# A change to a kernel

A Trainium2 kernel in Tile for eight cores. Each change is traced through the code before it is run; then its result is given, and at the end why.

## The inputs

From the reference program:

~~~python
D_MODEL = 2048
BATCH = 1
SEQ = 256
DEPTH = 1
CHUNK = 64
HEAD_DIM = 128
N_MIX_HEADS = D_MODEL // HEAD_DIM
SB_HEADS = N_MIX_HEADS // 2
RET_HEADS = N_MIX_HEADS - SB_HEADS
SB_WIDTH = SB_HEADS * HEAD_DIM
RET_WIDTH = RET_HEADS * HEAD_DIM
MIX_WIDTH = SB_WIDTH + RET_WIDTH
IN_WIDTH = 3 * SB_WIDTH + 4 * RET_WIDTH
Q_BLOCK = 128
ROPE_THETA = 10000.0
PEER_HEADS = 8
PEER_KEYS = 128
PEER_EXPERTS = PEER_KEYS * PEER_KEYS
PEER_KEY_DIM = 256
PEER_HALF = PEER_KEY_DIM // 2
PEER_TOPK = 16
PEER_TOKEN_BLOCK = 128
LN_EPS = 1e-5
NORM_EPS = 1e-6
DEEPNORM_ALPHA = (2.0 * DEPTH) ** 0.25
DEEPNORM_BETA = (8.0 * DEPTH) ** -0.25
kernel_name = 'hybrid_sb_retention_peer_block'
_drawn_inputs = setup_float32
def setup_float32(seed: int = 0) -> dict:
    key = jax.random.key(0)
    ks = jax.random.split(key, 14)
    f32 = jnp.float32
    def nrm(k, shape, scale):
        return scale * jax.random.normal(k, shape, f32)
    return {
        'x': jax.random.normal(ks[0], (BATCH, SEQ, D_MODEL), f32),
        'w_in': nrm(ks[1], (DEPTH, D_MODEL, IN_WIDTH), D_MODEL ** -0.5),
        'sb_norm_w': 1.0 + nrm(ks[2], (DEPTH, SB_WIDTH), 0.02),
        'ret_norm_w': 1.0 + nrm(ks[3], (DEPTH, RET_WIDTH), 0.02),
        'w_out': nrm(ks[4], (DEPTH, MIX_WIDTH, D_MODEL), DEEPNORM_BETA * MIX_WIDTH ** -0.5),
        'ln1_w': 1.0 + nrm(ks[5], (DEPTH, D_MODEL), 0.02),
        'ln1_b': nrm(ks[6], (DEPTH, D_MODEL), 0.02),
        'w_pq': nrm(ks[7], (DEPTH, D_MODEL, PEER_HEADS * PEER_KEY_DIM), D_MODEL ** -0.5),
        'sub_keys': nrm(ks[8], (DEPTH, PEER_HEADS, 2, PEER_KEYS, PEER_HALF), PEER_HALF ** -0.5),
        'expert_u': nrm(ks[9], (DEPTH, PEER_EXPERTS, D_MODEL), D_MODEL ** -0.5),
        'expert_v': nrm(ks[10], (DEPTH, PEER_EXPERTS, D_MODEL), DEEPNORM_BETA),
        'ln2_w': 1.0 + nrm(ks[11], (DEPTH, D_MODEL), 0.02),
        'ln2_b': nrm(ks[12], (DEPTH, D_MODEL), 0.02),
    }
def setup_float32(seed=0):
    import zlib
    import numpy as np
    out = dict(_drawn_inputs(seed))
    spreads = {}
    factors = {'ret_norm_w': 3.145, 'ln2_w': 8.46, 'ln2_b': 8.457, 'sb_norm_w': 2.842}
    for name, (base, spread) in spreads.items():
        noise = np.random.default_rng([zlib.crc32(name.encode()), seed]).standard_normal(out[name].shape)
        drawn = base * np.exp(spread * noise) if base else spread * noise
        out[name] = __import__('jax').numpy.asarray(drawn.astype(out[name].dtype))
    for name, factor in factors.items():
        out[name] = (out[name] * factor).astype(out[name].dtype)
    return out
def setup_inputs():
    return {k: jnp.asarray(v).astype(jnp.bfloat16) for k, v in setup_float32(0).items()}
~~~

## The kernel

This version passes the check below.

~~~python
import math
from contextlib import ExitStack
import ml_dtypes
import numpy as np
import concourse.bass as bass
import concourse.tile as tile
from concourse import masks, mybir
BF = mybir.dt.bfloat16
F32 = mybir.dt.float32
U32 = mybir.dt.uint32
HF = mybir.dt.float16
ACT = mybir.ActivationFunctionType
OP = mybir.AluOpType
ALL = ("core_a", "core_b", "hbm")
GROUPS = [list(range(8))]
ALPHA = 2.0 ** 0.25
SCALE = 128.0 ** -0.5
LN_EPS = 1e-5
NORM_EPS = 1e-6
def input_shard_spec():
    return {
        "w_out": (None, None, ALL),
        "w_pq": (None, None, ALL),
        "sb_norm_w": (None, ALL),
        "ret_norm_w": (None, ALL),
        "ln1_w": (None, ALL),
        "ln1_b": (None, ALL),
        "sub_keys": (None, ALL, None, None, None),
        "expert_u": (None, ALL, None),
        "expert_v": (None, ALL, None),
    }
def _tables():
    inv = 10000.0 ** (-np.arange(0, 128, 2, dtype=np.float64) / 128)
    ang = np.arange(256)[None, :] * np.concatenate([inv, inv])[:, None]
    cs = np.concatenate([np.cos(ang), np.sin(ang)], 1)
    i = np.arange(256)
    dec = np.zeros((8, 128, 384))
    for h in range(8):
        lg = math.log1p(-(2.0 ** (-5.0 - h)))
        d = np.exp(lg * np.abs(i[:, None] - i[None, :])) * ((i[:, None] // 64) <= (i[None, :] // 64))
        dec[h, :, 0:256] = d[0:128]
        dec[h, :, 256:384] = d[128:256, 128:256]
    qs = np.ones((8, 128, 1))
    qs[1] = SCALE
    qs[5] = SCALE
    p = np.arange(128)
    tok = p // 8
    blk = (tok[:, None] == tok[None, :]) / 2048.0
    row = p % 8
    sel = (np.arange(8)[:, None] == row[None, :]).astype(np.float64)
    bf = ml_dtypes.bfloat16
    return cs.astype(bf), dec.reshape(1024, 384).astype(bf), qs.reshape(1024, 1).astype(np.float32), blk.astype(np.float32), sel.astype(bf)
def kernel(tc, ins, outs):
    nc = tc.nc
    pid = nc.partition_id()
    cs_d, dec_d, qs_d, blk_d, sel_d = (nc.inline_tensor(a, name=n) for a, n in zip(_tables(), ("cstab", "dectab", "qstab", "blktab", "seltab")))
    with ExitStack() as es:
        _build(tc, nc, pid, ins, outs, es, cs_d, dec_d, qs_d, blk_d, sel_d)
def _build(tc, nc, pid, ins, outs, es, cs_d, dec_d, qs_d, blk_d, sel_d):
    x = ins["x"][0]
    w_in = ins["w_in"][0].rearrange("(k p) c -> p k c", p=128)
    w_out = ins["w_out"][0].rearrange("(k p) c -> p k c", p=128)
    w_pq = ins["w_pq"][0].rearrange("(k p) c -> p k c", p=128)
    eu = ins["expert_u"][0].rearrange("(n p) d -> p n d", p=128)
    ev = ins["expert_v"][0].rearrange("(n p) d -> p n d", p=128)
    out = outs[0][0]
    V, S, G, P = nc.vector, nc.scalar, nc.gpsimd, nc.tensor
    C = es.enter_context(tc.sbuf_pool(name="consts", bufs=1))
    M = es.enter_context(tc.sbuf_pool(name="arena", bufs=1))
    PT = es.enter_context(tc.psum_pool(name="pt", bufs=2))
    PA = es.enter_context(tc.psum_pool(name="pa", bufs=6))
    def mm(o, l, r, start=False, stop=True):
        return P.matmul(o, lhsT=l, rhs=r, start=start, stop=stop, skip_group_check=True)
    def pa():
        return PA.tile([128, 512], F32, name="acc")
    def sync_after(ins_, other):
        tc.add_manual_dep(ins_.ins, other.ins.name, mybir.DependencyInfo(mybir.DependencyClass.Sync, mybir.DependencyReason.DATA), reason="gate")
    class Region:
        def __init__(self, lo, hi):
            self.cur, self.hi = lo * 1024, hi * 1024
        def tile(self, shape, dt, name):
            n = int(np.prod(shape[1:])) * (4 if dt in (F32, U32) else 2)
            n = (n + 31) // 32 * 32
            assert self.cur + n <= self.hi, (name, self.cur, n, self.hi)
            t_ = M.tile(shape, dt, name=name, offset=self.cur)
            self.cur += n
            return t_
    uT = C.tile([128, 16, 2048], BF, name="uT")
    x1T = C.tile([128, 8, 2, 256], HF, name="x1T")
    Gt = C.tile([128, 16, 256], BF, name="Gt")
    ident = C.tile([128, 128], BF, name="ident")
    identh = C.tile([128, 128], HF, name="identh")
    trineg = C.tile([128, 128], HF, name="trineg")
    negones = C.tile([128, 128], HF, name="negones")
    o128 = C.tile([128, 128], BF, name="o128")
    o2048 = C.tile([128, 1], BF, name="o2048")
    rot = C.tile([128, 128], BF, name="rot")
    negmask = C.tile([128, 128], BF, name="negmask")
    cen = C.tile([128, 128], BF, name="cen")
    iota2 = C.tile([128, 256], BF, name="iota2")
    cs = C.tile([128, 512], BF, name="cs")
    dec = C.tile([128, 384], BF, name="dec")
    qs = C.tile([128, 1], F32, name="qs")
    nw = C.tile([128, 8], BF, name="nw")
    skn = C.tile([128, 2, 128], BF, name="skn")
    skT = C.tile([128, 2, 128], BF, name="skT")
    w2r = C.tile([128, 2, 256], F32, name="w2r")
    xres = C.tile([128, 2, 256], BF, name="xres")
    epsn = C.tile([128, 1], F32, name="epsn")
    epsl = C.tile([128, 1], F32, name="epsl")
    ebase = C.tile([128, 1], F32, name="ebase")
    ones8 = C.tile([8, 128], F32, name="ones8")
    blk = C.tile([128, 128], F32, name="blk")
    sel = C.tile([8, 128], BF, name="sel")
    w2b = C.tile([8, 2, 256], BF, name="w2b")
    win = Region(0, 32).tile([128, 16, 1024], BF, "win")
    xs = Region(32, 40).tile([128, 2, 2048], BF, "xs")
    xT = Region(40, 48).tile([128, 16, 256], BF, "xT")
    wo = Region(48, 56).tile([128, 16, 256], BF, "wo")
    wp = Region(56, 64).tile([128, 16, 256], BF, "wp")
    uslot = [72, 104, 108] + [4 * i for i in range(8)] + [72] + [4 * i for i in range(4)]
    ust = [Region(o, o + 4) for o in uslot]
    masks.make_identity(nc, ident[:])
    V.tensor_copy(identh[:], ident[:])
    V.memset(epsn[:], NORM_EPS)
    V.memset(epsl[:], LN_EPS)
    V.memset(ebase[:], math.e)
    V.memset(ones8[:], 1.0)
    V.memset(o128[:], 1.0 / 128)
    V.memset(o2048[:], 1.0 / 2048)
    V.memset(negones[:], -1.0)
    V.tensor_scalar(cen[:], ident[:], -1.0 / 128, None, op0=OP.add)
    G.memset(trineg[:], -1.0)
    G.affine_select(out=trineg[:], in_=trineg[:], compare_op=OP.is_ge, fill=0.0, base=0, pattern=[[-1, 128]], channel_multiplier=1)
    G.memset(negmask[:], -30000.0)
    G.affine_select(out=negmask[:], in_=negmask[:], compare_op=OP.is_ge, fill=0.0, base=0, pattern=[[-1, 128]], channel_multiplier=1)
    G.memset(rot[:], 0.0)
    G.affine_select(out=rot[:], in_=rot[:], compare_op=OP.not_equal, fill=-1.0, base=-64, pattern=[[-1, 128]], channel_multiplier=1)
    G.affine_select(out=rot[:], in_=rot[:], compare_op=OP.not_equal, fill=1.0, base=64, pattern=[[-1, 128]], channel_multiplier=1)
    G.iota(iota2[:].rearrange("p (i b) -> p i b", b=2), pattern=[[1, 128], [0, 2]], base=0, channel_multiplier=0, allow_small_or_imprecise_dtypes=True)
    S.preload_act_table_set("natural_log_exp_and_others")
    ms = es.enter_context(tc.manual_schedule(engines={mybir.EngineType.PE, mybir.EngineType.Activation, mybir.EngineType.DVE, mybir.EngineType.SP}))
    mcol = ((pid + 6) % 7) * 1024
    xv = x.rearrange("(a p) d -> p a d", p=128)
    for what in ("x0", "w0", "x1", "w1", "w2", "x2", "w3", "w4", "x3", "w5", "w6", "w7"):
        q = int(what[1])
        if what[0] == "x":
            nc.sync.dma_start(out=xs[:, :, q * 512 : (q + 1) * 512], in_=xv[:, :, q * 512 : (q + 1) * 512])
        else:
            nc.sync.dma_start(out=win[:, 2 * q : 2 * q + 2, :], in_=w_in[:, 2 * q : 2 * q + 2, bass.ds(mcol, 1024)])
    nc.sync.dma_start(out=qs[:], in_=qs_d[bass.ds(pid * 128, 128), :])
    nc.sync.dma_start(out=cs[:], in_=cs_d[:, :])
    nc.sync.dma_start(out=dec[:], in_=dec_d[bass.ds(pid * 128, 128), :])
    nc.sync.dma_start(out=nw[:, 0:1], in_=ins["sb_norm_w"].rearrange("o p -> p o"))
    nc.sync.dma_start(out=nw[:, 1:2], in_=ins["ret_norm_w"].rearrange("o p -> p o"))
    nc.sync.dma_start(out=nw[:, 2:4], in_=ins["ln1_w"].rearrange("o (j p) -> p (o j)", p=128))
    nc.sync.dma_start(out=nw[:, 4:6], in_=ins["ln1_b"].rearrange("o (j p) -> p (o j)", p=128))
    us = [None] * 16
    bulk = []
    def load(o, i, after=None, depth=99):
        d = nc.sync.dma_start(out=o, in_=i)
        if after is not None:
            sync_after(d, after)
        if len(bulk) >= depth:
            sync_after(d, bulk[-depth])
        bulk.append(d)
    def load_u(i, **kw):
        us[i] = ust[i].tile([128, 2048], BF, f"us{i}")
        load(us[i][:], eu[:, i, :], **kw)
    for i in range(3):
        load_u(i)
    def evac(i, o, a):
        if i % 2 == 0:
            return V.tensor_copy(o, a)
        return S.copy(o, a)
    def warm(n):
        pt = PT.tile([128, 8, 128], BF, name="tr")
        for j in range(n):
            P.transpose(pt[:, j % 8, :], ident[:], ident[:])
    def x_chunk(c):
        pt = PT.tile([128, 4, 2, 128], BF, name="tr")
        for kk in range(4):
            for tt in range(2):
                k = c * 4 + kk
                P.transpose(pt[:, kk, tt, :], xs[:, tt, k * 128 : (k + 1) * 128], ident[:])
        evac(c, xT[:, c * 4 : c * 4 + 4, :], pt[:].rearrange("p k a t -> p k (a t)"))
    pp = [pa() for _ in range(4)]
    def proj(c):
        for k in range(4 * c, 4 * c + 4):
            for i in range(8):
                mm(pp[i // 2][:, (i % 2) * 256 : (i % 2 + 1) * 256], win[:, k, i * 128 : (i + 1) * 128], xT[:, k, :], start=(k == 0 and i % 2 == 0), stop=(k == 15))
    warm(28)
    x_chunk(0)
    x_chunk(1)
    proj(0)
    x_chunk(2)
    proj(1)
    x_chunk(3)
    proj(2)
    proj(3)
    Ap = Region(76, 104)
    Rp = Region(104, 115)
    Qp = Region(64, 72)
    snd = Ap.tile([128, 8, 256], BF, "snd")
    rcv = Ap.tile([128, 8, 256], BF, "rcv")
    for i in range(4):
        o = snd[:, 2 * i : 2 * i + 2, :]
        a = pp[i][:].rearrange("p (a t) -> p a t", a=2)
        if i % 2 == 0:
            V.tensor_scalar(o, a, qs[:, 0:1], None, op0=OP.mult)
        else:
            pe_ = S.activation(o, a, ACT.Copy, scale=qs[:, 0:1])
    def exch(dst, src, **kw):
        with tc.collective(replica_groups=GROUPS, shared_outs=[dst], sems=1) as cc:
            (r,) = cc.sems
            cc.remote_dma_broadcast_einops(dst, src, remote_sem=r, **kw)
            cc.wait_inc(r, 16, acquire=[dst])
    units = iter([(i, hb) for i in range(16) for hb in range(2)])
    def fill(n, eng=None):
        for _ in range(n):
            u = next(units, None)
            if u is None:
                return
            i, hb = u
            pt = PT.tile([128, 8, 128], BF, name="tr")
            for j in range(8):
                k = hb * 8 + j
                P.transpose(pt[:, j, :], us[i][:, k * 128 : (k + 1) * 128], ident[:])
            evac(hb if eng is None else eng, uT[:, hb * 8 : (hb + 1) * 8, i * 128 : (i + 1) * 128], pt[:])
    exch(rcv[:], snd[:], rearrange="R p S f -> S p R f")
    load_u(3, after=pe_)
    load(wo[:], w_out)
    load_u(4)
    load_u(5)
    fill(4)
    qT, kT, vT, rqT, rkT, rvT, rgT = (rcv[:, m + 1, :] for m in range(7))
    mxA = Region(64, 72)
    mixs = Ap.tile([128, 2, 256], HF, "mixs")
    z = pa()
    mm(z[:, 0:256], kT[:, 0:128], qT, start=True)
    mm(z[:, 256:384], kT[:, 128:256], qT[:, 128:256])
    mm(z[:, 0:128], ident[:], negmask[:])
    mm(z[:, 256:384], ident[:], negmask[:])
    pr = pa()
    rqk = rcv[:, 4:6, :]
    mm(pr[:], rot[:], rqk, start=True)
    pv = pa()
    for kt in range(2):
        mm(pv[:, kt * 128 : (kt + 1) * 128], vT[:, kt * 128 : (kt + 1) * 128], ident[:], start=(kt == 0))
    for kt in range(2):
        mm(pv[:, 256 + kt * 128 : 256 + (kt + 1) * 128], rvT[:, kt * 128 : (kt + 1) * 128], cen[:])
    ab = Ap.tile([128, 384], F32, "ab")
    gs = Ap.tile([128, 256], F32, "gs")
    S.activation(ab[:], z[:, 0:384], ACT.Abs)
    S.activation(ab[:], ab[:], ACT.Exp, scale=-1.0)
    S.activation(ab[:], ab[:], ACT.Ln, bias=1.0)
    S.activation(gs[:], rgT, ACT.Exp, scale=-1.0)
    S.activation(gs[:], gs[:], ACT.Ln, bias=1.0)
    S.activation(gs[:], gs[:], ACT.Exp, scale=-1.0)
    r1 = Ap.tile([128, 2, 256], F32, "r1")
    r2 = Ap.tile([128, 2, 256], F32, "r2")
    rr = Ap.tile([128, 2, 256], BF, "rr")
    V.tensor_tensor(r1[:], rqk, cs[:, 0:256].unsqueeze(1).to_broadcast([128, 2, 256]), op=OP.mult)
    V.tensor_tensor(r2[:], pr[:].rearrange("p (a t) -> p a t", a=2), cs[:, 256:512].unsqueeze(1).to_broadcast([128, 2, 256]), op=OP.mult)
    V.tensor_tensor(rr[:], r1[:], r2[:], op=OP.add)
    sp = Ap.tile([128, 384], HF, "sp")
    V.scalar_tensor_tensor(sp[:], z[:, 0:384], 0.0, ab[:], op0=OP.max, op1=OP.add)
    vv = Ap.tile([128, 512], BF, "vv")
    V.tensor_copy(vv[:], pv[:])
    ps = pa()
    mm(ps[:, 0:256], rr[:, 1, 0:128], rr[:, 0, :], start=True)
    mm(ps[:, 256:384], rr[:, 1, 128:256], rr[:, 0, 128:256])
    mm(z[:, 0:256], trineg[:], sp[:, 0:256])
    mm(z[:, 128:256], negones[:], sp[:, 256:384])
    mm(z[:, 256:384], trineg[:], sp[:, 256:384])
    aT = Ap.tile([128, 384], BF, "aT")
    S.activation(aT[:], z[:, 0:384], ACT.Exp)
    sT = Ap.tile([128, 384], BF, "sT")
    V.tensor_tensor(sT[:], ps[:, 0:384], dec[:], op=OP.mult)
    pso, pro = pa(), pa()
    mm(pro[:, 0:256], vv[:, 256:384], sT[:, 0:256], start=True)
    mm(pro[:, 128:256], vv[:, 384:512], sT[:, 256:384])
    mm(pso[:, 0:256], vv[:, 0:128], aT[:, 0:256], start=True)
    mm(pso[:, 128:256], vv[:, 128:256], aT[:, 256:384])
    sq = Ap.tile([128, 512], BF, "sq")
    S.activation(sq[:, 256:512], pro[:, 0:256], ACT.Square)
    S.activation(sq[:, 0:256], pso[:, 0:256], ACT.Square)
    V.tensor_tensor(gs[:], rgT, gs[:], op=OP.mult)
    V.scalar_tensor_tensor(gs[:], gs[:], nw[:, 1:2], pro[:, 0:256], op0=OP.mult, op1=OP.mult)
    pn = [pa(), pa()]
    rs = Ap.tile([128, 512], F32, "rs")
    mxr = mxA.tile([128, 8, 256], HF, "mxr")
    mxs = mxA.tile([128, 8, 256], HF, "mxs")
    with tc.collective(replica_groups=GROUPS, shared_outs=[mxr[:], mxs[:]], sems=2) as cc:
        for h, dst in ((1, mxr), (0, mxs)):
            c = slice(h * 256, (h + 1) * 256)
            mm(pn[h][:, 0:256], o128[:], sq[:, c], start=True)
            S.activation(rs[:, c], pn[h][:, 0:256], ACT.Ln, bias=epsn[:])
            g0 = S.activation(rs[:, c], rs[:, c], ACT.Exp, scale=-0.5)
            if h:
                V.tensor_tensor(mixs[:, 1, :], gs[:], rs[:, c], op=OP.mult)
            else:
                V.scalar_tensor_tensor(mixs[:, 0, :], pso[:, 0:256], nw[:, 0:1], rs[:, c], op0=OP.mult, op1=OP.mult)
            cc.remote_dma_broadcast_einops(dst[:], mixs[:, h, :], remote_sem=cc.sems[1 - h], repeat="R p f -> S p R f")
        cc.wait_inc(cc.sems[0], 16, acquire=[mxr[:]])
        cc.wait_inc(cc.sems[1], 16, acquire=[mxs[:]])
    load_u(6, after=g0)
    load_u(7)
    load(wp[:], w_pq)
    fill(4)
    Lp = Region(76, 96)
    y = Lp.tile([128, 2, 256], F32, "y")
    yb = Lp.tile([128, 2, 256], BF, "yb")
    ysq = Lp.tile([128, 2, 256], BF, "ysq")
    py = [pa(), pa()]
    for j in range(2):
        for k in range(8):
            mm(py[j][:, 0:256], wo[:, k + 8, j * 128 : (j + 1) * 128], mxr[:, k, :], start=(k == 0), stop=False)
    fill(2)
    for j in range(2):
        for k in range(8):
            mm(py[j][:, 0:256], wo[:, k, j * 128 : (j + 1) * 128], mxs[:, k, :], stop=(k == 7))
        V.scalar_tensor_tensor(y[:, j, :], xT[:, bass.ds(pid * 2 + j, 1), :].rearrange("p a t -> p (a t)"), ALPHA, py[j][:, 0:256], op0=OP.mult, op1=OP.add)
        S.activation(ysq[:, j, :], y[:, j, :], ACT.Square)
        V.tensor_copy(yb[:, j, :], y[:, j, :])
    pst = pa()
    for j in range(2):
        mm(pst[0:1, 0:256], o2048[:], yb[:, j, :], start=(j == 0), stop=(j == 1))
        mm(pst[0:1, 256:512], o2048[:], ysq[:, j, :], start=False, stop=(j == 1))
    st = Lp.tile([1, 512], F32, "st")
    g1 = V.tensor_copy(st[:, 0:256], pst[0:1, 0:256])
    S.copy(st[:, 256:512], pst[0:1, 256:512])
    sts = Lp.tile([8, 512], F32, "sts")
    exch(sts[:], st[:], repeat="R p f -> S (R p) f")
    for i in range(8, 11):
        load_u(i, after=g1 if i == 8 else None)
    nc.sync.dma_start(out=skn[:], in_=ins["sub_keys"][0, 0].rearrange("c k d -> k c d"))
    for a, nm in enumerate(("ln2_w", "ln2_b")):
        nc.sync.dma_start(out=w2b[:, a, :], in_=ins[nm][0].rearrange("(q f) -> q f", q=8))
    nc.sync.dma_start(out=blk[:], in_=blk_d[:, :])
    nc.sync.dma_start(out=sel[:], in_=sel_d[:, :])
    fill(2, 1)
    pst2 = pa()
    mm(pst2[:, 0:256], ones8[:], sts[:, 0:256], start=True)
    mm(pst2[:, 256:512], ones8[:], sts[:, 256:512])
    fill(2, 1)
    m2 = Lp.tile([128, 256], F32, "m2")
    S.activation(m2[:], pst2[:, 0:256], ACT.Square)
    V.tensor_tensor(y[:], y[:], pst2[:, 0:256].unsqueeze(1).to_broadcast([128, 2, 256]), op=OP.subtract)
    V.tensor_tensor(m2[:], pst2[:, 256:512], m2[:], op=OP.subtract)
    S.activation(m2[:], m2[:], ACT.Ln, bias=epsl[:])
    S.activation(m2[:], m2[:], ACT.Exp, scale=-0.5)
    nwf = Lp.tile([128, 2], F32, "nwf")
    S.copy(nwf[:], nw[:, 4:6])
    x1m = Lp.tile([128, 2, 256], HF, "x1m")
    x1a = Lp.tile([128, 2, 256], BF, "x1a")
    for j in range(2):
        g2 = V.scalar_tensor_tensor(y[:, j, :], y[:, j, :], nw[:, 2 + j : 3 + j], m2[:], op0=OP.mult, op1=OP.mult)
        if j == 0:
            S.activation(x1m[:, j, :], y[:, j, :], ACT.Identity, bias=nwf[:, j : j + 1])
        else:
            V.tensor_scalar(x1m[:, j, :], y[:, j, :], nw[:, 4 + j : 5 + j], None, op0=OP.add)
    exch(x1T[:].rearrange("p r a t -> p r (a t)"), x1m[:].rearrange("p a t -> p (a t)"), repeat="R p f -> S p R f")
    for i in range(11, 16):
        load_u(i, after=g2 if i == 11 else None)
    for j in range(2):
        V.tensor_scalar(x1a[:, j, :], y[:, j, :], nw[:, 4 + j : 5 + j], ALPHA, op0=OP.add, op1=OP.mult)
    prs = PT.tile([128, 2, 2, 128], BF, name="tr")
    for tt in range(2):
        for j in range(2):
            P.transpose(prs[:, tt, j, :], x1a[:, j, tt * 128 : (tt + 1) * 128], ident[:])
    x1n = Lp.tile([128, 2, 256], BF, "x1n")
    S.copy(x1n[:], prs[:].rearrange("p a b c -> p a (b c)"))
    for tt in range(2):
        exch(xres[:, tt, :], x1n[:, tt, :], rearrange="R (S t) f -> S (t R) f")
    pk = PT.tile([128, 2, 128], BF, name="tr")
    for c in range(2):
        P.transpose(pk[:, c, :], skn[:, c, :], ident[:])
    V.tensor_copy(skT[:], pk[:])
    pw2 = pa()
    mm(pw2[:], sel[:], w2b[:].rearrange("p a f -> p (a f)"), start=True)
    S.copy(w2r[:].rearrange("p a f -> p (a f)"), pw2[:])
    fill(4)
    pq = [pa(), pa()]
    qh = Qp.tile([128, 2, 256], BF, "qh")
    ql = Qp.tile([128, 2, 256], BF, "ql")
    psc = [pa(), pa()]
    def q_mm(j, ks):
        for k in ks:
            mm(pq[j][:, 0:256], wp[:, k, j * 128 : (j + 1) * 128], x1T[:, k // 2, k % 2, :], start=(k == 0), stop=(k == 15))
    def q_split(j):
        S.copy(qh[:, j, :], pq[j][:, 0:256])
        V.tensor_tensor(ql[:, j, :], pq[j][:, 0:256], qh[:, j, :], op=OP.subtract)
    def scores(c):
        for tt in range(2):
            for i, s_ in enumerate((qh, ql)):
                mm(psc[c][:, tt * 128 : (tt + 1) * 128], s_[:, c, tt * 128 : (tt + 1) * 128], skT[:, c, :], start=(tt == 0 and i == 0), stop=(i == 1))
    q_mm(0, range(16))
    q_split(0)
    q_mm(1, range(8))
    scores(0)
    q_mm(1, range(8, 16))
    q_split(1)
    def u_tile(i):
        ph = pa()
        for k in range(16):
            mm(ph[:, 0:256], uT[:, k, i * 128 : (i + 1) * 128], x1T[:, k // 2, k % 2, :], start=(k == 0), stop=(k == 15))
        gel.append(S.activation(Gt[:, i, :], ph[:, 0:256], ACT.Gelu))
        if i >= 3:
            load(vt[i - 3][:], ev[:, i - 3, :], after=gel[i - 2])
    gel, vt = [], []
    for i in range(16):
        vt.append(M.tile([128, 2048], BF, name=f"v{i}", offset=4096 * i))
    s1 = Qp.tile([128, 2, 2, 128], F32, "s1")
    S.preload_act_table_set("gelu_and_others")
    v16 = Rp.tile([128, 2, 2, 16], F32, "v16")
    i16 = Rp.tile([128, 2, 2, 16], U32, "i16")
    cand = Rp.tile([128, 2, 16, 16], F32, "cand")
    cand2 = Rp.tile([128, 2, 256], F32, "cand2")
    best = Rp.tile([128, 2, 16], F32, "best")
    pos = Rp.tile([128, 2, 16], U32, "pos")
    abu = Rp.tile([128, 2, 2, 16], U32, "abu")
    abf = Rp.tile([128, 2, 2, 16], BF, "abf")
    i16f = Rp.tile([128, 2, 2, 16], BF, "i16f")
    eq = Rp.tile([128, 2, 2, 16, 16], BF, "eq")
    gex = Rp.tile([128, 2, 16], F32, "gex")
    gsum = Rp.tile([128, 2, 2], F32, "gsum")
    pick = Rp.tile([128, 2, 3, 16], BF, "pick")
    fill(2, 1)
    scores(1)
    iota16 = iota2[:, 0:32].rearrange("p (a b) -> p a b", b=2)[:, :, 0]
    for c in range(2):
        sc = [psc[c][:, tt * 128 : (tt + 1) * 128] for tt in range(2)]
        for tt in range(2):
            V.max(v16[:, tt, c, 0:8], sc[tt])
        for tt in range(2):
            V.match_replace(s1[:, tt, c, :], v16[:, tt, c, 0:8], sc[tt], imm_value=-3e38)
            V.max_index(i16[:, tt, c, 0:8], v16[:, tt, c, 0:8], sc[tt])
        for tt in range(2):
            V.max(v16[:, tt, c, 8:16], s1[:, tt, c, :])
        for tt in range(2):
            V.max_index(i16[:, tt, c, 8:16], v16[:, tt, c, 8:16], s1[:, tt, c, :])
    cf = [cand[:, tt].rearrange("p a b -> p (a b)") for tt in range(2)]
    for tt in range(2):
        V.tensor_tensor(cand[:, tt], v16[:, tt, 0, :].unsqueeze(2).to_broadcast([128, 16, 16]), v16[:, tt, 1, :].unsqueeze(1).to_broadcast([128, 16, 16]), op=OP.add)
    V.tensor_copy(i16f[:], i16[:])
    for tt in range(2):
        V.max(best[:, tt, 0:8], cf[tt])
    for tt in range(2):
        V.match_replace(cand2[:, tt, :], best[:, tt, 0:8], cf[tt], imm_value=-3e38)
    for tt in range(2):
        V.max(best[:, tt, 8:16], cand2[:, tt, :])
    for tt in range(2):
        V.tensor_scalar(gex[:, tt, :], best[:, tt, :], best[:, tt, 0:1], None, op0=OP.subtract)
        G.tensor_tensor(gex[:, tt, :], ebase[:].to_broadcast([128, 16]), gex[:, tt, :], op=OP.pow)
    for tt in range(2):
        V.max_index(pos[:, tt, 0:8], best[:, tt, 0:8], cf[tt])
        V.max_index(pos[:, tt, 8:16], best[:, tt, 8:16], cand2[:, tt, :])
    V.tensor_scalar(abu[:, :, 0, :], pos[:], 4, None, op0=OP.logical_shift_right)
    V.tensor_scalar(abu[:, :, 1, :], pos[:], 15, None, op0=OP.bitwise_and)
    V.tensor_copy(abf[:], abu[:])
    for tt in range(2):
        V.tensor_tensor(eq[:, tt], abf[:, tt].unsqueeze(3).to_broadcast([128, 2, 16, 16]), iota16.unsqueeze(1).unsqueeze(1).to_broadcast([128, 2, 16, 16]), op=OP.is_equal)
    for tt in range(2):
        V.tensor_tensor(eq[:, tt], eq[:, tt], i16f[:, tt].unsqueeze(2).to_broadcast([128, 2, 16, 16]), op=OP.mult)
    with nc.allow_low_precision("indices below 128 are exact"):
        for tt in range(2):
            V.tensor_reduce(pick[:, tt, 0:2, :], eq[:, tt], axis=mybir.AxisListType.X, op=OP.add)
    V.tensor_reduce(gsum[:, :, 0:1], gex[:], axis=mybir.AxisListType.X, op=OP.add)
    V.reciprocal(gsum[:, :, 1:2], gsum[:, :, 0:1])
    V.tensor_tensor(pick[:, :, 2, :], gex[:], gsum[:, :, 1:2].to_broadcast([128, 2, 16]), op=OP.mult)
    for i in range(6):
        fill(2, 1)
        u_tile(i)
    ptk = PT.tile([16, 2, 3, 128], BF, name="tr")
    for tt in range(2):
        for v in range(3):
            P.transpose(ptk[:, tt, v, :], pick[:, tt, v, :], ident[:])
    psnd = Rp.tile([16, 8, 3, 32], BF, "psnd")
    prcv = Rp.tile([128, 3, 32], BF, "prcv")
    for tt in range(2):
        V.tensor_copy(psnd[:, tt * 4 : (tt + 1) * 4], ptk[:, tt].rearrange("p v (s t) -> p s v t", s=4))
    exch(prcv[:].rearrange("p v t -> p (v t)"), psnd[:].rearrange("p s v t -> p (s v t)"), rearrange="R p (S f) -> S (R p) f")
    u_tile(6)
    fill(2, 1)
    u_tile(7)
    Wp = Region(64, 96)
    O1 = Wp.tile([128, 16, 256], BF, "O1")
    O2 = Wp.tile([128, 16, 256], BF, "O2")
    Ws = Wp.tile([128, 128, 32], BF, "Ws")
    Wr = Wp.tile([128, 8, 16, 32], BF, "Wr")
    def r4(t_):
        return t_.rearrange("p a (i b) -> p a i b", b=2)
    def pk4(v):
        return prcv[:, v, :].rearrange("p (a b) -> p a b", b=2).unsqueeze(2).to_broadcast([128, 16, 128, 2])
    io4 = iota2[:].rearrange("p (i b) -> p i b", b=2).unsqueeze(1).to_broadcast([128, 16, 128, 2])
    W4 = [128, 4, 128, 2]
    io4 = iota2[:].rearrange("p (i b) -> p i b", b=2).unsqueeze(1).to_broadcast(W4)
    def w_group(g):
        a4 = slice(g * 4, g * 4 + 4)
        o1, o2 = r4(O1[:, a4, :]), r4(O2[:, a4, :])
        V.tensor_tensor(o1, io4, pk4(0)[:, a4], op=OP.is_equal)
        V.tensor_tensor(o2, io4, pk4(1)[:, a4], op=OP.is_equal)
        V.tensor_tensor(o2, o2, pk4(2)[:, a4], op=OP.mult)
        for hb in range(2):
            pw = pa()
            for s_ in range(4):
                t_ = hb * 4 + s_
                mm(pw[:, s_ * 128 : (s_ + 1) * 128], o2[:, t_ // 2, :, t_ % 2], o1[:, t_ // 2, :, t_ % 2], start=(s_ == 0))
            t0 = g * 8 + hb * 4
            S.copy(Ws[:, :, t0 : t0 + 4].rearrange("p i t -> p t i"), pw[:].rearrange("p (t i) -> p t i", t=4))
    for g in range(4):
        u_tile(8 + g)
        w_group(g)
    exch(Wr[:].rearrange("p r i t -> p r (i t)"), Ws[:].rearrange("p i t -> p (i t)"), rearrange="R p (S f) -> S p R f")
    for i in range(12, 16):
        u_tile(i)
    for i in range(13, 16):
        load(vt[i][:], ev[:, i, :], after=gel[i])
    S.preload_act_table_set("natural_log_exp_and_others")
    for i in range(16):
        g_ = Gt[:, i, :].rearrange("p (r t) -> p r t", r=8)
        V.tensor_tensor(g_, g_, Wr[:, :, i, :], op=OP.mult)
    T = [Region(64 + 20 * tt, 84 + 20 * tt) for tt in range(2)]
    ob = [[T[tt].tile([128, 1024], BF, f"ob{tt}{h}") for h in range(2)] for tt in range(2)]
    orc = [[T[tt].tile([128, 8, 128], BF, f"orc{tt}{h}") for h in range(2)] for tt in range(2)]
    fg = [T[tt].tile([128, 8, 256], BF, f"fg{tt}") for tt in range(2)]
    def v_half(tt, h, mid=()):
        ps_ = [pa() for _ in range(2)]
        for i in range(16):
            vh = vt[i][:].rearrange("p (q h f) -> p h q f", q=8, h=2)[:, h]
            for c in range(2):
                mm(ps_[c][:], Gt[:, i, tt * 128 : (tt + 1) * 128], vh[:, 4 * c : 4 * c + 4, :], start=(i == 0), stop=(i == 15))
            for at, f in mid:
                if at == i:
                    f()
        for c in range(2):
            evac(c, ob[tt][h][:, c * 512 : (c + 1) * 512], ps_[c][:])
        exch(orc[tt][h][:], ob[tt][h][:], rearrange="R (S t) (q f) -> S (t q) R f", sizes={"q": 8})
    ps2, ag, fo, fb = ({}, {}, {}, {})
    def gather_sum(tt, h):
        if h == 0:
            ps2[tt] = pa()
            mm(ps2[tt][:, 0:256], ident[:], xres[:, tt, :], start=True, stop=False)
        for r in range(8):
            mm(ps2[tt][:, h * 128 : (h + 1) * 128], ident[:], orc[tt][h][:, r, :], stop=(r == 7))
    def stats(tt):
        ag[tt] = T[tt].tile([128, 4], F32, f"ag{tt}")
        fo[tt] = T[tt].tile([128, 256], F32, f"fo{tt}")
        V.tensor_reduce(ag[tt][:, 0:1], ps2[tt][:, 0:256], axis=mybir.AxisListType.X, op=OP.add)
        S.activation(fo[tt][:], ps2[tt][:, 0:256], ACT.Square, accum_out=ag[tt][:, 1:2])
    def apply(tt):
        pm = pa()
        mm(pm[:, 0:2], blk[:], ag[tt][:, 0:2], start=True)
        V.tensor_copy(ag[tt][:, 2:4], pm[:, 0:2])
        V.scalar_tensor_tensor(ag[tt][:, 1:2], ag[tt][:, 2:3], ag[tt][:, 2:3], ag[tt][:, 3:4], op0=OP.mult, op1=OP.subtract)
        S.activation(ag[tt][:, 1:2], ag[tt][:, 1:2], ACT.Ln, scale=-1.0, bias=epsl[:])
        S.activation(ag[tt][:, 1:2], ag[tt][:, 1:2], ACT.Exp, scale=-0.5)
        fb[tt] = T[tt].tile([128, 256], BF, f"fb{tt}")
        V.scalar_tensor_tensor(fo[tt][:], ps2[tt][:, 0:256], ag[tt][:, 2:3], w2r[:, 0, :], op0=OP.subtract, op1=OP.mult)
        V.scalar_tensor_tensor(fb[tt][:], fo[tt][:], ag[tt][:, 1:2], w2r[:, 1, :], op0=OP.mult, op1=OP.add)
        exch(fg[tt][:], fb[tt][:], repeat="R p f -> S p R f")
        nc.sync.dma_start(out=out[tt * 128 : (tt + 1) * 128, :].rearrange("(r t) (q f) -> (t q) r f", r=8, q=8), in_=fg[tt][:])
    def sum1(tt):
        gather_sum(tt, 1)
        stats(tt)
    v_half(0, 0)
    v_half(0, 1, [(6, lambda: gather_sum(0, 0))])
    v_half(1, 0, [(6, lambda: sum1(0)), (10, lambda: apply(0))])
    v_half(1, 1, [(6, lambda: gather_sum(1, 0))])
    sum1(1)
    apply(1)
~~~

## The check

Each version is built for the chip and then run in the instruction-level simulator with its race detector on. The run must end, and the outputs must be finite and agree with the reference within bounds. A version can fail by a data race, a semaphore race, a deadlock, NaN or inf, wrong values, a read of memory that it has not written, or a refusal by the build. The simulator fills memory that was never written with NaN and refuses most reads of bytes that still belong to an earlier tile. Tile gives a tile its slot at its first write; tiles of one tag take their slots in the order in which the code first writes them, while other ready work may be reordered; a deadlock over slots is found when the kernel is built.

## Change 1, to the kernel above

~~~diff
--- before.py
+++ after.py
@@ -112,6 +112,8 @@
     ones8 = C.tile([8, 128], F32, name="ones8")
     blk = C.tile([128, 128], F32, name="blk")
     sel = C.tile([8, 128], BF, name="sel")
+    sts = C.tile([8, 512], F32, name="sts")
+    prcv = C.tile([128, 3, 32], BF, name="prcv")
     w2b = C.tile([8, 2, 256], BF, name="w2b")
     win = Region(0, 32).tile([128, 16, 1024], BF, "win")
     xs = Region(32, 40).tile([128, 2, 2048], BF, "xs")
@@ -155,6 +157,11 @@
     nc.sync.dma_start(out=nw[:, 1:2], in_=ins["ret_norm_w"].rearrange("o p -> p o"))
     nc.sync.dma_start(out=nw[:, 2:4], in_=ins["ln1_w"].rearrange("o (j p) -> p (o j)", p=128))
     nc.sync.dma_start(out=nw[:, 4:6], in_=ins["ln1_b"].rearrange("o (j p) -> p (o j)", p=128))
+    nc.sync.dma_start(out=skn[:], in_=ins["sub_keys"][0, 0].rearrange("c k d -> k c d"))
+    for a, nm in enumerate(("ln2_w", "ln2_b")):
+        nc.sync.dma_start(out=w2b[:, a, :], in_=ins[nm][0].rearrange("(q f) -> q f", q=8))
+    nc.sync.dma_start(out=blk[:], in_=blk_d[:, :])
+    nc.sync.dma_start(out=sel[:], in_=sel_d[:, :])
     us = [None] * 16
     bulk = []
     def load(o, i, after=None, depth=99):
@@ -174,9 +181,9 @@
             return V.tensor_copy(o, a)
         return S.copy(o, a)
     def warm(n):
-        pt = PT.tile([128, 8, 128], BF, name="tr")
+        pt = pa()
         for j in range(n):
-            P.transpose(pt[:, j % 8, :], ident[:], ident[:])
+            mm(pt[:, 0:128], ident[:], ident[:], start=True)
     def x_chunk(c):
         pt = PT.tile([128, 4, 2, 128], BF, name="tr")
         for kk in range(4):
@@ -210,31 +217,60 @@
             V.tensor_scalar(o, a, qs[:, 0:1], None, op0=OP.mult)
         else:
             pe_ = S.activation(o, a, ACT.Copy, scale=qs[:, 0:1])
-    def exch(dst, src, **kw):
-        with tc.collective(replica_groups=GROUPS, shared_outs=[dst], sems=1) as cc:
-            (r,) = cc.sems
-            cc.remote_dma_broadcast_einops(dst, src, remote_sem=r, **kw)
-            cc.wait_inc(r, 16, acquire=[dst])
+    class Block:
+        def __init__(self, outs_):
+            self.cm = tc.collective(replica_groups=GROUPS, shared_outs=outs_, sems=len(outs_))
+            self.cc = self.cm.__enter__()
+            self.i = 0
+        def send(self, dst, src, **kw):
+            sem = self.cc.sems[self.i]
+            self.i += 1
+            self.cc.remote_dma_broadcast_einops(dst, src, remote_sem=sem, **kw)
+            return lambda: self.cc.wait_inc(sem, 16, acquire=[dst])
+        def exch(self, dst, src, **kw):
+            self.send(dst, src, **kw)()
+        def close(self):
+            self.cm.__exit__(None, None, None)
+    mxA = Region(64, 72)
+    mxr = mxA.tile([128, 8, 256], HF, "mxr")
+    mxs = mxA.tile([128, 8, 256], HF, "mxs")
+    B1 = Block([rcv[:], mxr[:], mxs[:], sts[:], x1T[:].rearrange("p r a t -> p r (a t)"), xres[:, 0, :], xres[:, 1, :], prcv[:].rearrange("p v t -> p (v t)")])
+    exch = B1.exch
     units = iter([(i, hb) for i in range(16) for hb in range(2)])
-    def fill(n, eng=None):
+    def fill_pe(n):
+        done = []
         for _ in range(n):
             u = next(units, None)
             if u is None:
-                return
+                break
             i, hb = u
             pt = PT.tile([128, 8, 128], BF, name="tr")
             for j in range(8):
                 k = hb * 8 + j
                 P.transpose(pt[:, j, :], us[i][:, k * 128 : (k + 1) * 128], ident[:])
+            done.append((i, hb, pt))
+        return done
+    def fill_ev(done, eng=None):
+        for i, hb, pt in done:
             evac(hb if eng is None else eng, uT[:, hb * 8 : (hb + 1) * 8, i * 128 : (i + 1) * 128], pt[:])
+    def fill(n, eng=None):
+        for _ in range(n):
+            fill_ev(fill_pe(1), eng)
     exch(rcv[:], snd[:], rearrange="R p S f -> S p R f")
     load_u(3, after=pe_)
     load(wo[:], w_out)
     load_u(4)
-    load_u(5)
-    fill(4)
+    pk = PT.tile([128, 2, 128], BF, name="tr")
+    for c in range(2):
+        P.transpose(pk[:, c, :], skn[:, c, :], ident[:])
+    V.tensor_copy(skT[:], pk[:])
+    pw2 = pa()
+    mm(pw2[:], sel[:], w2b[:].rearrange("p a f -> p (a f)"), start=True)
+    S.copy(w2r[:].rearrange("p a f -> p (a f)"), pw2[:])
+    nwf = C.tile([128, 2], F32, name="nwf")
+    S.copy(nwf[:], nw[:, 4:6])
+    fill(3, 0)
     qT, kT, vT, rqT, rkT, rvT, rgT = (rcv[:, m + 1, :] for m in range(7))
-    mxA = Region(64, 72)
     mixs = Ap.tile([128, 2, 256], HF, "mixs")
     z = pa()
     mm(z[:, 0:256], kT[:, 0:128], qT, start=True)
@@ -289,25 +325,24 @@
     V.scalar_tensor_tensor(gs[:], gs[:], nw[:, 1:2], pro[:, 0:256], op0=OP.mult, op1=OP.mult)
     pn = [pa(), pa()]
     rs = Ap.tile([128, 512], F32, "rs")
-    mxr = mxA.tile([128, 8, 256], HF, "mxr")
-    mxs = mxA.tile([128, 8, 256], HF, "mxs")
-    with tc.collective(replica_groups=GROUPS, shared_outs=[mxr[:], mxs[:]], sems=2) as cc:
-        for h, dst in ((1, mxr), (0, mxs)):
-            c = slice(h * 256, (h + 1) * 256)
-            mm(pn[h][:, 0:256], o128[:], sq[:, c], start=True)
-            S.activation(rs[:, c], pn[h][:, 0:256], ACT.Ln, bias=epsn[:])
-            g0 = S.activation(rs[:, c], rs[:, c], ACT.Exp, scale=-0.5)
-            if h:
-                V.tensor_tensor(mixs[:, 1, :], gs[:], rs[:, c], op=OP.mult)
-            else:
-                V.scalar_tensor_tensor(mixs[:, 0, :], pso[:, 0:256], nw[:, 0:1], rs[:, c], op0=OP.mult, op1=OP.mult)
-            cc.remote_dma_broadcast_einops(dst[:], mixs[:, h, :], remote_sem=cc.sems[1 - h], repeat="R p f -> S p R f")
-        cc.wait_inc(cc.sems[0], 16, acquire=[mxr[:]])
-        cc.wait_inc(cc.sems[1], 16, acquire=[mxs[:]])
-    load_u(6, after=g0)
-    load_u(7)
-    load(wp[:], w_pq)
-    fill(4)
+    waits = []
+    for h, dst in ((1, mxr), (0, mxs)):
+        c = slice(h * 256, (h + 1) * 256)
+        mm(pn[h][:, 0:256], o128[:], sq[:, c], start=True)
+        S.activation(rs[:, c], pn[h][:, 0:256], ACT.Ln, bias=epsn[:])
+        S.activation(rs[:, c], rs[:, c], ACT.Exp, scale=-0.5)
+        if h:
+            V.tensor_tensor(mixs[:, 1, :], gs[:], rs[:, c], op=OP.mult)
+        else:
+            g0 = V.scalar_tensor_tensor(mixs[:, 0, :], pso[:, 0:256], nw[:, 0:1], rs[:, c], op0=OP.mult, op1=OP.mult)
+        waits.append(B1.send(dst[:], mixs[:, h, :], repeat="R p f -> S p R f"))
+    for w_ in waits:
+        w_()
+    for i in range(5, 8):
+        load_u(i, after=g0 if i == 5 else None)
+    for _ in range(4):
+        fill(1)
+        warm(6)
     Lp = Region(76, 96)
     y = Lp.tile([128, 2, 256], F32, "y")
     yb = Lp.tile([128, 2, 256], BF, "yb")
@@ -316,7 +351,6 @@
     for j in range(2):
         for k in range(8):
             mm(py[j][:, 0:256], wo[:, k + 8, j * 128 : (j + 1) * 128], mxr[:, k, :], start=(k == 0), stop=False)
-    fill(2)
     for j in range(2):
         for k in range(8):
             mm(py[j][:, 0:256], wo[:, k, j * 128 : (j + 1) * 128], mxs[:, k, :], stop=(k == 7))
@@ -330,28 +364,21 @@
     st = Lp.tile([1, 512], F32, "st")
     g1 = V.tensor_copy(st[:, 0:256], pst[0:1, 0:256])
     S.copy(st[:, 256:512], pst[0:1, 256:512])
-    sts = Lp.tile([8, 512], F32, "sts")
     exch(sts[:], st[:], repeat="R p f -> S (R p) f")
     for i in range(8, 11):
         load_u(i, after=g1 if i == 8 else None)
-    nc.sync.dma_start(out=skn[:], in_=ins["sub_keys"][0, 0].rearrange("c k d -> k c d"))
-    for a, nm in enumerate(("ln2_w", "ln2_b")):
-        nc.sync.dma_start(out=w2b[:, a, :], in_=ins[nm][0].rearrange("(q f) -> q f", q=8))
-    nc.sync.dma_start(out=blk[:], in_=blk_d[:, :])
-    nc.sync.dma_start(out=sel[:], in_=sel_d[:, :])
-    fill(2, 1)
+    fill(2, 0)
+    warm(6)
     pst2 = pa()
     mm(pst2[:, 0:256], ones8[:], sts[:, 0:256], start=True)
     mm(pst2[:, 256:512], ones8[:], sts[:, 256:512])
-    fill(2, 1)
+    held = fill_pe(2)
     m2 = Lp.tile([128, 256], F32, "m2")
     S.activation(m2[:], pst2[:, 0:256], ACT.Square)
     V.tensor_tensor(y[:], y[:], pst2[:, 0:256].unsqueeze(1).to_broadcast([128, 2, 256]), op=OP.subtract)
     V.tensor_tensor(m2[:], pst2[:, 256:512], m2[:], op=OP.subtract)
     S.activation(m2[:], m2[:], ACT.Ln, bias=epsl[:])
     S.activation(m2[:], m2[:], ACT.Exp, scale=-0.5)
-    nwf = Lp.tile([128, 2], F32, "nwf")
-    S.copy(nwf[:], nw[:, 4:6])
     x1m = Lp.tile([128, 2, 256], HF, "x1m")
     x1a = Lp.tile([128, 2, 256], BF, "x1a")
     for j in range(2):
@@ -361,8 +388,9 @@
         else:
             V.tensor_scalar(x1m[:, j, :], y[:, j, :], nw[:, 4 + j : 5 + j], None, op0=OP.add)
     exch(x1T[:].rearrange("p r a t -> p r (a t)"), x1m[:].rearrange("p a t -> p (a t)"), repeat="R p f -> S p R f")
+    load(wp[:], w_pq, after=g2)
     for i in range(11, 16):
-        load_u(i, after=g2 if i == 11 else None)
+        load_u(i)
     for j in range(2):
         V.tensor_scalar(x1a[:, j, :], y[:, j, :], nw[:, 4 + j : 5 + j], ALPHA, op0=OP.add, op1=OP.mult)
     prs = PT.tile([128, 2, 2, 128], BF, name="tr")
@@ -371,16 +399,23 @@
             P.transpose(prs[:, tt, j, :], x1a[:, j, tt * 128 : (tt + 1) * 128], ident[:])
     x1n = Lp.tile([128, 2, 256], BF, "x1n")
     S.copy(x1n[:], prs[:].rearrange("p a b c -> p a (b c)"))
-    for tt in range(2):
-        exch(xres[:, tt, :], x1n[:, tt, :], rearrange="R (S t) f -> S (t R) f")
-    pk = PT.tile([128, 2, 128], BF, name="tr")
-    for c in range(2):
-        P.transpose(pk[:, c, :], skn[:, c, :], ident[:])
-    V.tensor_copy(skT[:], pk[:])
-    pw2 = pa()
-    mm(pw2[:], sel[:], w2b[:].rearrange("p a f -> p (a f)"), start=True)
-    S.copy(w2r[:].rearrange("p a f -> p (a f)"), pw2[:])
+    for w_ in [B1.send(xres[:, tt, :], x1n[:, tt, :], rearrange="R (S t) f -> S (t R) f") for tt in range(2)]:
+        w_()
+    S.preload_act_table_set("gelu_and_others")
+    fill_ev(held)
     fill(4)
+    def u_tile(i):
+        ph = pa()
+        for k in range(16):
+            mm(ph[:, 0:256], uT[:, k, i * 128 : (i + 1) * 128], x1T[:, k // 2, k % 2, :], start=(k == 0), stop=(k == 15))
+        gel.append(S.activation(Gt[:, i, :], ph[:, 0:256], ACT.Gelu))
+        if i >= 3:
+            load(vt[i - 3][:], ev[:, i - 3, :], after=gel[i - 2])
+    gel, vt = [], []
+    for i in range(16):
+        vt.append(M.tile([128, 2048], BF, name=f"v{i}", offset=4096 * i))
+    for i in range(3):
+        u_tile(i)
     pq = [pa(), pa()]
     qh = Qp.tile([128, 2, 256], BF, "qh")
     ql = Qp.tile([128, 2, 256], BF, "ql")
@@ -400,19 +435,7 @@
     q_mm(1, range(8))
     scores(0)
     q_mm(1, range(8, 16))
-    q_split(1)
-    def u_tile(i):
-        ph = pa()
-        for k in range(16):
-            mm(ph[:, 0:256], uT[:, k, i * 128 : (i + 1) * 128], x1T[:, k // 2, k % 2, :], start=(k == 0), stop=(k == 15))
-        gel.append(S.activation(Gt[:, i, :], ph[:, 0:256], ACT.Gelu))
-        if i >= 3:
-            load(vt[i - 3][:], ev[:, i - 3, :], after=gel[i - 2])
-    gel, vt = [], []
-    for i in range(16):
-        vt.append(M.tile([128, 2048], BF, name=f"v{i}", offset=4096 * i))
     s1 = Qp.tile([128, 2, 2, 128], F32, "s1")
-    S.preload_act_table_set("gelu_and_others")
     v16 = Rp.tile([128, 2, 2, 16], F32, "v16")
     i16 = Rp.tile([128, 2, 2, 16], U32, "i16")
     cand = Rp.tile([128, 2, 16, 16], F32, "cand")
@@ -426,8 +449,6 @@
     gex = Rp.tile([128, 2, 16], F32, "gex")
     gsum = Rp.tile([128, 2, 2], F32, "gsum")
     pick = Rp.tile([128, 2, 3, 16], BF, "pick")
-    fill(2, 1)
-    scores(1)
     iota16 = iota2[:, 0:32].rearrange("p (a b) -> p a b", b=2)[:, :, 0]
     for c in range(2):
         sc = [psc[c][:, tt * 128 : (tt + 1) * 128] for tt in range(2)]
@@ -436,6 +457,10 @@
         for tt in range(2):
             V.match_replace(s1[:, tt, c, :], v16[:, tt, c, 0:8], sc[tt], imm_value=-3e38)
             V.max_index(i16[:, tt, c, 0:8], v16[:, tt, c, 0:8], sc[tt])
+        if c == 0:
+            q_split(1)
+            fill(2, 1)
+            scores(1)
         for tt in range(2):
             V.max(v16[:, tt, c, 8:16], s1[:, tt, c, :])
         for tt in range(2):
@@ -469,7 +494,7 @@
     V.tensor_reduce(gsum[:, :, 0:1], gex[:], axis=mybir.AxisListType.X, op=OP.add)
     V.reciprocal(gsum[:, :, 1:2], gsum[:, :, 0:1])
     V.tensor_tensor(pick[:, :, 2, :], gex[:], gsum[:, :, 1:2].to_broadcast([128, 2, 16]), op=OP.mult)
-    for i in range(6):
+    for i in range(3, 7):
         fill(2, 1)
         u_tile(i)
     ptk = PT.tile([16, 2, 3, 128], BF, name="tr")
@@ -477,11 +502,10 @@
         for v in range(3):
             P.transpose(ptk[:, tt, v, :], pick[:, tt, v, :], ident[:])
     psnd = Rp.tile([16, 8, 3, 32], BF, "psnd")
-    prcv = Rp.tile([128, 3, 32], BF, "prcv")
     for tt in range(2):
         V.tensor_copy(psnd[:, tt * 4 : (tt + 1) * 4], ptk[:, tt].rearrange("p v (s t) -> p s v t", s=4))
     exch(prcv[:].rearrange("p v t -> p (v t)"), psnd[:].rearrange("p s v t -> p (s v t)"), rearrange="R p (S f) -> S (R p) f")
-    u_tile(6)
+    B1.close()
     fill(2, 1)
     u_tile(7)
     Wp = Region(64, 96)
@@ -494,6 +518,7 @@
     def pk4(v):
         return prcv[:, v, :].rearrange("p (a b) -> p a b", b=2).unsqueeze(2).to_broadcast([128, 16, 128, 2])
     io4 = iota2[:].rearrange("p (i b) -> p i b", b=2).unsqueeze(1).to_broadcast([128, 16, 128, 2])
+    B2 = Block([Wr[:].rearrange("p r i t -> p r (i t)")])
     W4 = [128, 4, 128, 2]
     io4 = iota2[:].rearrange("p (i b) -> p i b", b=2).unsqueeze(1).to_broadcast(W4)
     def w_group(g):
@@ -510,9 +535,11 @@
             t0 = g * 8 + hb * 4
             S.copy(Ws[:, :, t0 : t0 + 4].rearrange("p i t -> p t i"), pw[:].rearrange("p (t i) -> p t i", t=4))
     for g in range(4):
+        fill(2, 1)
         u_tile(8 + g)
         w_group(g)
-    exch(Wr[:].rearrange("p r i t -> p r (i t)"), Ws[:].rearrange("p i t -> p (i t)"), rearrange="R p (S f) -> S p R f")
+    B2.exch(Wr[:].rearrange("p r i t -> p r (i t)"), Ws[:].rearrange("p i t -> p (i t)"), rearrange="R p (S f) -> S p R f")
+    B2.close()
     for i in range(12, 16):
         u_tile(i)
     for i in range(13, 16):
@@ -525,6 +552,7 @@
     ob = [[T[tt].tile([128, 1024], BF, f"ob{tt}{h}") for h in range(2)] for tt in range(2)]
     orc = [[T[tt].tile([128, 8, 128], BF, f"orc{tt}{h}") for h in range(2)] for tt in range(2)]
     fg = [T[tt].tile([128, 8, 256], BF, f"fg{tt}") for tt in range(2)]
+    B3 = Block([orc[0][0][:], orc[0][1][:], fg[0][:], orc[1][0][:], orc[1][1][:], fg[1][:]])
     def v_half(tt, h, mid=()):
         ps_ = [pa() for _ in range(2)]
         for i in range(16):
@@ -536,8 +564,8 @@
                     f()
         for c in range(2):
             evac(c, ob[tt][h][:, c * 512 : (c + 1) * 512], ps_[c][:])
-        exch(orc[tt][h][:], ob[tt][h][:], rearrange="R (S t) (q f) -> S (t q) R f", sizes={"q": 8})
-    ps2, ag, fo, fb = ({}, {}, {}, {})
+        B3.exch(orc[tt][h][:], ob[tt][h][:], rearrange="R (S t) (q f) -> S (t q) R f", sizes={"q": 8})
+    ps2, ag, fo, fb, sm = ({}, {}, {}, {}, {})
     def gather_sum(tt, h):
         if h == 0:
             ps2[tt] = pa()
@@ -547,11 +575,13 @@
     def stats(tt):
         ag[tt] = T[tt].tile([128, 4], F32, f"ag{tt}")
         fo[tt] = T[tt].tile([128, 256], F32, f"fo{tt}")
-        V.tensor_reduce(ag[tt][:, 0:1], ps2[tt][:, 0:256], axis=mybir.AxisListType.X, op=OP.add)
-        S.activation(fo[tt][:], ps2[tt][:, 0:256], ACT.Square, accum_out=ag[tt][:, 1:2])
+        sm[tt] = T[tt].tile([128, 8], F32, f"sm{tt}"), T[tt].tile([128, 8], F32, f"sq{tt}")
+        V.tensor_reduce(sm[tt][0][:, 0:1], ps2[tt][:, 0:256], axis=mybir.AxisListType.X, op=OP.add)
+        S.activation(fo[tt][:], ps2[tt][:, 0:256], ACT.Square, accum_out=sm[tt][1][:, 0:1])
     def apply(tt):
         pm = pa()
-        mm(pm[:, 0:2], blk[:], ag[tt][:, 0:2], start=True)
+        mm(pm[:, 0:1], blk[:], sm[tt][0][:, 0:1], start=True)
+        mm(pm[:, 1:2], blk[:], sm[tt][1][:, 0:1])
         V.tensor_copy(ag[tt][:, 2:4], pm[:, 0:2])
         V.scalar_tensor_tensor(ag[tt][:, 1:2], ag[tt][:, 2:3], ag[tt][:, 2:3], ag[tt][:, 3:4], op0=OP.mult, op1=OP.subtract)
         S.activation(ag[tt][:, 1:2], ag[tt][:, 1:2], ACT.Ln, scale=-1.0, bias=epsl[:])
@@ -559,7 +589,7 @@
         fb[tt] = T[tt].tile([128, 256], BF, f"fb{tt}")
         V.scalar_tensor_tensor(fo[tt][:], ps2[tt][:, 0:256], ag[tt][:, 2:3], w2r[:, 0, :], op0=OP.subtract, op1=OP.mult)
         V.scalar_tensor_tensor(fb[tt][:], fo[tt][:], ag[tt][:, 1:2], w2r[:, 1, :], op0=OP.mult, op1=OP.add)
-        exch(fg[tt][:], fb[tt][:], repeat="R p f -> S p R f")
+        B3.exch(fg[tt][:], fb[tt][:], repeat="R p f -> S p R f")
         nc.sync.dma_start(out=out[tt * 128 : (tt + 1) * 128, :].rearrange("(r t) (q f) -> (t q) r f", r=8, q=8), in_=fg[tt][:])
     def sum1(tt):
         gather_sum(tt, 1)
@@ -567,6 +597,7 @@
     v_half(0, 0)
     v_half(0, 1, [(6, lambda: gather_sum(0, 0))])
     v_half(1, 0, [(6, lambda: sum1(0)), (10, lambda: apply(0))])
-    v_half(1, 1, [(6, lambda: gather_sum(1, 0))])
+    v_half(1, 1, [(8, lambda: gather_sum(1, 0))])
     sum1(1)
     apply(1)
+    B3.close()
~~~

### Trace

1. The diff, in order:
 - `sts` and `prcv` move from the arena to `C`.
 - Loads of `skn`, `w2b`, `blk`, `sel` move early on SP.
 - `warm` uses a `pa()` bank and matmuls instead of a `tr` tile.
 - `exch` becomes class `Block`, one collective with many semaphores. B1 has 8, B2 has 1, B3 has 6. `mxr`, `mxs` are made before B1.
 - `fill` splits into `fill_pe` and `fill_ev`.
 - `skT`, `w2r`, `nwf` are built early, and `fill(4)` becomes `fill(3, 0)`.
 - Mix sends return waits, `load_u(5)` is delayed, and `wp` loads after `g2`.
 - `held = fill_pe(2)` keeps two `tr` tiles across `prs`.
 - The gelu table loads earlier, `u_tile(0..2)` move ahead of the queries, and `scores(1)` moves into the top-k loop.
 - Fills move into the `w_group` loop.
 - Statistics go to `sm`, with two matmuls into `pm`. One gather moves from 6 to 8.

2. SBUF bytes per partition.
 - C before: 81920 (`uT`, `x1T`, `Gt`), 2048 (eight 128x128 two-byte tiles) and 8896 for the rest, total 92864. Added: `sts` 2048, `prcv` 192, `nwf` 32, giving 95136.
 - The arena tops out in `Rp`: 106496 + 9312 (without `prcv`) = 115808.
 - Sum 210944 against about 208 KiB = 212992. It fits with about 1,900 spare.

3. Semaphore mapping. B1 outs are rcv, mxr, mxs, sts, x1T, xres0, xres1, prcv. The sends come as rcv, then `(1, mxr)`, `(0, mxs)`, sts, x1T, xres 0 and 1, prcv, so indices 0..7 match. B3 outs are orc00, orc01, fg0, orc10, orc11, fg1. `apply(0)` runs at i=10 inside `v_half(1, 0)`, before that half's own exchange, so fg0 takes index 2 and orc10 index 3. Each semaphore has one send and one `wait_inc(sem, 16, ...)`. No wait can be met by another transfer's count.

4. Buffers claimed when a block opens. B1 needs all eight at once: rcv at 80-84 KiB, mxr/mxs at 64-72 KiB, the others in C. None overlap, and nothing earlier occupies those ranges. B2's Wr sits at 88-96 KiB; the Ap and Lp tiles there have had their last use. B3's orc and fg overlap O1, O2, Ws and Wr. B3 is opened after the multiplies that read `Wr`, and their release can complete.

5. Do rcv and mxr stay owned until `B1.close()`? `st` lies at 80-82 KiB over rcv and is written before `exch(sts...)`. `qh` lies at 64 KiB over mxr, before the prcv exchange. If the exit of the collective touched every shared output, `st` would wait for the close, which waits for `st`: a deadlock. The printed accessors of rcv end with the `rgT` multiply, and those of mxr with the `py` matmuls. What `__exit__` does is not printed, so no fault is shown; this remains a risk.

6. Units, numbered i*2+hb. `fill(3, 0)` takes 0-2; four single fills take 3-6; `fill(2, 0)` takes 7, 8; held takes 9 = (4,1) and 10 = (5,0); `fill(4)` 11-14; top-k 15, 16; the i=3..6 loop 17-24; after the close 25, 26; the groups 27-31, with the last three `fill_pe(1)` calls returning an empty list.
 - us5, needed by unit 10, is loaded after `g0`.
 - `u_tile(6)` needs units 12, 13; `u_tile(8)` needs 16, 17; `u_tile(15)` needs 30, 31. All are issued earlier.

7. `tr` has two slots. held fills both, then `prs` is written before `fill_ev(held)`. Is that a cycle? held[0] has hb=1, so ScalarE evacuates it, behind `S.copy(x1n[:], prs...)`. If `prs` had to take that slot, it would be a cycle. held[1] has hb=0, so VectorE evacuates it, and its queue holds only the `x1a` operations before that copy, none depending on `prs`. The slot of held[1] therefore frees, and slots come from a free pool, so `prs` takes that one. ScalarE then copies `prs` and evacuates held[0]. It closes, provided the pool does not rotate strictly.

8. Arena overlap of us14/us15 with us5/us6. `load_u(14)` at 8 KiB is coded before unit 11 reads us5, and `load_u(15)` at 12 KiB before units 12, 13 read us6. A slot is given at first write, after release by all accessors, so SP waits. PE reaches units 11-13 using us5 and us6, whose loads are ahead on SP. No cycle.

9. Overlap of v0-v3 with us12-us15. `u_tile(3)` queues v0 at 0 KiB after unit 18, while us12 is read by units 24 and 25. v0 waits for unit 25, v1 for 27, v2 for 29, v3 for 31, which is in group 2. Does PE need anything behind v0 on SP before unit 31? All us loads and `wp` are ahead of it; what follows on SP is only v loads, first used in `v_half`. Group 0 needs prcv, sent by the collective. Were that send issued from SP it would sit behind v3 and close a cycle through `w_group(0)`. The issuing engine is not printed. The manual schedule leaves out GpSimd, so a GpSimd issue is plausible but not shown.

10. PSUM banks. `warm` tiles have no reader and free after their last matmul. Around the scores, pq0, pq1, psc0 and psc1 take at most four of six slots, and the `ph` tiles drain through Gelu. In `apply`, `mm(pm[:, 0:1], ..., start=True)` clears the bank's written-bits and the matmul into column 1 then overwrites. The Trainium skill's PSUM page states that groups on disjoint columns may do this when only the first has `first_mm`. Correct.

11. Query order. `q_split(1)` now follows the first `max`, `match_replace`, `max_index` on c=0. Its PE inputs were issued earlier, and `scores(1)` is issued before the c=1 iteration reads `psc[1]`. `q_split(0)` copies on ScalarE behind three Gelus, whose matmuls are already ahead on PE. No cycle.

12. Activation tables. After the early gelu load, ScalarE runs only Copy and Gelu until `natural_log_exp_and_others` is loaded again before the statistics. The Trainium skill says a missing function yields silent garbage, with copy present in every set; no Exp or Ln falls in between, as `gex` uses GpSimd `pow`.

13. Moved reads. `skn`, `w2b`, `sel`, `blk` are loaded by SP before their new uses. `nwf` is written by `S.copy` before the `x1m` bias. `sm` columns are written by `tensor_reduce` and `accum_out` before the two matmuls. `ag[:, 2:4]` is written before `ag[:, 1:2]` is computed from it. All operands are legal SBUF or PSUM accesses.

14. Weighing. No printed line yields a race, wrong value or unwritten read. The remaining doubt is a deadlock: the long-lived B1 outputs (step 5), the `prs` slot (step 7), or SP blocked on v3 (step 9). The riskiest new access is `prs` while both slots are held; the VectorE evacuation of held[1] closes it. The forecast is a pass, with deadlock the main alternative.

Verdict before the run: it passes the check (chance of passing: 68 in 100).

### Result

The version passed the check.

## Why change 1 passed

A near version read memory that it had not written, or went out of bounds:

~~~text
concourse.bass_interp.WorkerFailure: Worker process crashed during simulation: 1 (exit code 1), 2 (exit code 1), 3 (exit code 1), 4 (exit code 1), 5 (exit code 1), 6 (exit code 1), 7 (exit code 1), 8 (exit code 1)
Worker 1 raised RuntimeError: Attempt to read data for sbuf tensor uT_113 (id: 6) accessed memory that's uninitialized
(The other workers' errors are in this exception's `raised`, and on stderr.)
~~~

From that version to this one:

~~~diff
--- before.py
+++ after.py
@@ -536,4 +536,5 @@
             S.copy(Ws[:, :, t0 : t0 + 4].rearrange("p i t -> p t i"), pw[:].rearrange("p (t i) -> p t i", t=4))
     for g in range(4):
+        fill(2, 1)
         u_tile(8 + g)
         w_group(g)
~~~

The easiest place to break is the count of transposes that build `uT`. `units` holds 32 entries, two for each of 16 tiles, and each must reach `uT` before the `u_tile` that reads it.

Outside the group loop this version takes 3 + 4 + 2 + 2 (`held`) + 4 + 2 + 8 + 2 = 27, units 0 to 26. Unit 26 is `(13, 0)`. The remaining five, `(13, 1)`, both halves of tile 14 and both of tile 15, come only from `fill(2, 1)` ahead of `u_tile(8 + g)`: 27 and 28 in group 0, 29 and 30 in group 1, 31 in group 2. The last three `fill_pe(1)` calls find `units` empty. All five precede `u_tile(13)` to `u_tile(15)` in the code.

The near version lacks that one line, so those columns of `uT` are never written, and its message names `uT_113` as uninitialized. It does not name the slice. The first bad read is likely `uT[:, k, i * 128 : (i + 1) * 128]` at `i` = 13, `k` = 8, since `u_tile(8)` to `u_tile(12)` need only units 16 to 25.

The kernel before the change asked for 34 units and so had all 32. The deciding rule, every read column written first, comes from the check's statement and the message; the count comes from the code. No chip run of the near version is shown.

The trace in hindsight. The forecast was right. Step 6 decided it: its recount gives 27 units before the groups and "the groups 27-31", and the near version shows that the fills in the groups are needed; step 14 ranked another access as riskiest. Step 4 is false in "B3's orc and fg overlap O1, O2, Ws and Wr": `Ws` is at 80 to 88 KiB, while orc and fg take 68 to 76 and 88 to 96, so they miss `Ws`; only the two `ob[1]` tiles, at 84 to 88, overlap it. Step 4 also places `Lp` tiles under `Wr`, but the `Lp` tiles of this version end at 86 KiB, so only `Ap` tiles lie at 88 to 96. Step 7's "only the `x1a` operations" leaves out the `y`, `m2` and `x1m` operations that VectorE also runs between `fill_pe(2)` and `fill_ev(held)`; none reads `prs`, so its conclusion stands. Step 9's "only v loads" leaves out the output stores, which PE does not need. Steps 5, 7 and 9 rested on unprinted behaviour: the collective's exit, slot choice and the sends' issuer. The pass settles that none deadlocked here. For step 5, `wait_inc` by default executes nothing and holds no engine.

To carry over. When a change moves or removes calls that draw from a shared work iterator, recount every draw against the iterator's length and check that each item is drawn before its reader.
